# A change to a kernel

A Trainium2 kernel in Tile. Each change is traced through the code before it is run; then its result is given, and at the end why.

## The inputs

From the reference program:

~~~python
D_MODEL = 1024
BATCH = 1
SEQ = 256
DEPTH = 1
N_MEM = 256
CONV_CH = D_MODEL
CONV_WIDTH = 31
N_HEADS = 8
HEAD_DIM = D_MODEL // N_HEADS
ATTN_W = N_HEADS * HEAD_DIM
IDX_HEADS = 8
IDX_DIM = 64
TOPK_MAX = 256
Q_BLOCK = 128
X_HEADS = 4
X_HEAD_DIM = 128
X_W = X_HEADS * X_HEAD_DIM
D_FF = 4 * D_MODEL
EPS = 1e-6
IN_SIZES = (CONV_CH, CONV_CH, ATTN_W, ATTN_W, ATTN_W, IDX_HEADS * IDX_DIM, IDX_DIM, IDX_HEADS, D_MODEL, D_MODEL)
IN_WIDTH = sum(IN_SIZES)
kernel_name = "hybrid_conformer_dsa_gated_block"
_drawn_inputs = setup_inputs
def setup_inputs(seed: int = 0) -> dict:
    key = jax.random.key(seed)
    ks = jax.random.split(key, 24)
    f32 = jnp.float32
    def w(k, shape, fan_in):
        return jax.random.normal(k, shape, f32) * (fan_in ** -0.5)
    def gain(k, shape):
        return 1.0 + 0.02 * jax.random.normal(k, shape, f32)
    def bias(k, shape):
        return 0.02 * jax.random.normal(k, shape, f32)
    return {
        "x": jax.random.normal(ks[0], (BATCH, SEQ, D_MODEL), f32),
        "mem": jax.random.normal(ks[1], (BATCH, N_MEM, D_MODEL), f32),
        "norm_mix_g": gain(ks[2], (DEPTH, D_MODEL)),
        "w_in": w(ks[3], (DEPTH, D_MODEL, IN_WIDTH), D_MODEL),
        "b_gate": bias(ks[4], (DEPTH, 2 * D_MODEL)),
        "conv_w": w(ks[5], (DEPTH, CONV_WIDTH, CONV_CH), CONV_WIDTH),
        "conv_b": bias(ks[6], (DEPTH, CONV_CH)),
        "conv_ln_g": gain(ks[7], (DEPTH, CONV_CH)),
        "conv_ln_b": bias(ks[8], (DEPTH, CONV_CH)),
        "w_conv_out": w(ks[9], (DEPTH, CONV_CH, D_MODEL), CONV_CH),
        "w_attn_out": w(ks[10], (DEPTH, ATTN_W, D_MODEL), ATTN_W),
        "w_mix_out": w(ks[11], (DEPTH, D_MODEL, D_MODEL), D_MODEL),
        "norm_x_g": gain(ks[12], (DEPTH, D_MODEL)),
        "norm_mem_g": gain(ks[13], (DEPTH, D_MODEL)),
        "wx_q": w(ks[14], (DEPTH, D_MODEL, X_W), D_MODEL),
        "wx_kv": w(ks[15], (DEPTH, D_MODEL, 2 * X_W), D_MODEL),
        "wx_o": w(ks[16], (DEPTH, X_W, D_MODEL), X_W),
        "norm_ffn_g": gain(ks[17], (DEPTH, D_MODEL)),
        "w_ff1": w(ks[18], (DEPTH, D_MODEL, D_FF), D_MODEL),
        "w_ff2": w(ks[19], (DEPTH, D_FF, D_MODEL), D_FF),
        "norm_final_g": gain(ks[20], (D_MODEL,)),
    }
def setup_inputs(seed=0):
    import zlib
    import numpy as np
    out = dict(_drawn_inputs(seed))
    spreads = {}
    factors = {'norm_mix_g': 3.263,
     'b_gate': 8.0,
     'conv_b': 3.866,
     'conv_ln_g': 7.228,
     'conv_ln_b': 8.0,
     'norm_x_g': 8.0,
     'norm_mem_g': 8.0,
     'norm_ffn_g': 9.772,
     'norm_final_g': 8.86}
    for name, (base, spread) in spreads.items():
        noise = np.random.default_rng([zlib.crc32(name.encode()), seed]).standard_normal(out[name].shape)
        drawn = base * np.exp(spread * noise) if base else spread * noise
        out[name] = __import__('jax').numpy.asarray(drawn.astype(out[name].dtype))
    for name, factor in factors.items():
        out[name] = (out[name] * factor).astype(out[name].dtype)
    return out
~~~

## The kernel

This version passes the check below.

~~~python
from contextlib import ExitStack
import concourse.bass as bass
import concourse.tile as tile
from concourse import mybir
from concourse.masks import make_identity
from concourse._compat import with_exitstack
F32 = mybir.dt.float32
F32R = mybir.dt.float32r
BF16 = mybir.dt.bfloat16
AF = mybir.ActivationFunctionType
ALU = mybir.AluOpType
AX = mybir.AxisListType
PSUM = bass.MemoryType.PSUM
P = 128
D = 1024
S = 256
KT = D // P
EPS = 1e-6
TAPS = 31
NH = 8
HD = 128
XH = 4
K_TOP = 64
IDX_SCALE = float((8 ** -0.5) * (64 ** -0.5))
ATT_SCALE = float(HD ** -0.5)
NEG_FILL = -1.0e38
NEG_TAKEN = -3.4e38
NEG_BIAS = -1.0e30
STREAM = (
    [("conv", i) for i in range(4)]
    + [("qi", i) for i in range(2)]
    + [("ki", 0)]
    + [("conv", i) for i in range(4, 8)]
    + [("gc", i) for i in range(4)]
    + [("ga", i) for i in range(4)]
    + [("v", i) for i in range(4)]
    + [(n, i) for i in range(4) for n in ("q", "k")]
    + [("xk", i) for i in range(2)]
    + [("ao", i) for i in range(4)]
    + [("co", i) for i in range(4)]
    + [("mix", i) for i in range(4)]
    + [("xq", i) for i in range(2)]
    + [("xv", i) for i in range(2)]
    + [("xo", i) for i in range(2)]
    + [("f1", 0)]
    + [(n, i) for i in range(15) for n, i in (("f1", i + 1), ("f2", i))]
    + [("f2", 15)]
)
INDEX = {c: n for n, c in enumerate(c for c in STREAM if c[0] != "ki")}
NK = 136
N_CHUNK = KT * S
class Counted:
    def __init__(self, engine, price):
        self.engine, self.price, self.total = engine, price, 0.0
    def __getattr__(self, name):
        fn = getattr(self.engine, name)
        def call(*args, **kwargs):
            out = kwargs["out"] if "out" in kwargs else args[0]
            n = 1
            for d in out.shape[1:]:
                n *= d
            self.total += self.price(n, args, kwargs)
            return fn(*args, **kwargs)
        return call
def pe_price(n, args, kwargs):
    return n / 2.4 * (1 if args[1].dtype == F32R else 4) + 3
def dve_price(n, args, kwargs):
    return (n + 70) / 0.96
@with_exitstack
def block_kernel(ctx, tc, x, xt, mem, memt, wst, wki, vecs, convw, out):
    nc = tc.nc
    ctx.enter_context(tc.manual_schedule())
    pe = Counted(nc.tensor, pe_price)
    dve = Counted(nc.vector, dve_price)
    act = nc.scalar.activation
    cst = ctx.enter_context(tc.tile_pool(name="cst", bufs=1))
    big = ctx.enter_context(tc.tile_pool(name="big", bufs=1))
    raws = ctx.enter_context(tc.tile_pool(name="raws", bufs=3))
    highs = ctx.enter_context(tc.tile_pool(name="highs", bufs=3))
    lows = ctx.enter_context(tc.tile_pool(name="lows", bufs=3))
    work = ctx.enter_context(tc.tile_pool(name="work", bufs=2))
    small = ctx.enter_context(tc.tile_pool(name="small", bufs=4))
    psum = ctx.enter_context(tc.tile_pool(name="psum", bufs=2, space=PSUM))
    def t8(name, dt=F32, shape=(P, KT, S)):
        return big.tile(list(shape), dt, tag="t8", bufs=12, name=name)
    def w2(name, dt=F32, shape=(P, 512)):
        return work.tile(list(shape), dt, tag="w2", bufs=8, name=name)
    def bank(tag, bufs, name):
        return psum.tile([P, 512], F32, tag=tag, bufs=bufs, name=name)
    def ps_mm(name):
        return bank("mm", 2, name)
    def ps_acc(name):
        return bank("acc", 4, name)
    def ps_aux(name):
        return bank("aux", 2, name)
    loaded, prepared = {}, {}
    nload = [0]
    split_jobs = []
    low_jobs = []
    def load():
        if nload[0] >= len(STREAM):
            return
        key = STREAM[nload[0]]
        raw = raws.tile([P, N_CHUNK], F32, tag="raw", name=f"raw{nload[0]}")
        hi = highs.tile([P, N_CHUNK], F32R, tag="hi", name=f"hi{nload[0]}")
        lo = lows.tile([P, N_CHUNK], F32R, tag="lo", name=f"lo{nload[0]}")
        n = KT * NK if key[0] == "ki" else N_CHUNK
        src = wki if key[0] == "ki" else wst[INDEX[key]]
        parts = 2 if nload[0] < 2 else 1
        for q in range(parts):
            ns = slice(q * n // parts, (q + 1) * n // parts)
            nc.sync.dma_start(raw[:, ns], src[:, ns])
        nload[0] += 1
        prepared[key] = (hi, lo)
        for q in range(2):
            split_jobs.append((raw, hi, lo, slice(q * n // 2, (q + 1) * n // 2), q))
    def split_high():
        if split_jobs:
            raw, hi, lo, ns, q = split_jobs.pop(0)
            act(hi[:, ns], raw[:, ns], AF.Copy)
            low_jobs.append((raw, hi, lo, ns, q))
    def split_low():
        if low_jobs:
            raw, hi, lo, ns, q = low_jobs.pop(0)
            dve.tensor_tensor(out=lo[:, ns], in0=raw[:, ns], in1=hi[:, ns].bitcast(F32), op=ALU.subtract)
            if q == 1:
                load()
    def weights(kind, i, kt):
        hi, lo = prepared.pop((kind, i))
        n = KT * NK if kind == "ki" else N_CHUNK
        return (
            hi[:, :n].rearrange("p (k n) -> p k n", k=kt),
            lo[:, :n].rearrange("p (k n) -> p k n", k=kt),
        )
    chains, fill = [], []
    def tick():
        split_low()
        split_high()
        for c in list(chains):
            if next(c, "end") == "end":
                chains.remove(c)
        while fill and dve.total < pe.total:
            fill.pop(0)()
        dve.total = max(dve.total, pe.total - 2000)
    def finish(chain):
        while chain in chains:
            tick()
    def start(gen):
        chains.append(gen)
        return gen
    def split(hi, lo, src):
        act(hi, src, AF.Copy)
        dve.tensor_tensor(out=lo, in0=src, in1=hi.bitcast(F32), op=ALU.subtract)
    def mm3(ps, ah, al, bh, bl, start, stop):
        pe.matmul(ps, ah, bh, start=start, stop=False)
        pe.matmul(ps, ah, bl, start=False, stop=False)
        pe.matmul(ps, al, bh, start=False, stop=stop)
    def tile_b(ps, w, ct, x2, nkt=KT):
        cs = slice(ct * P, ct * P + P)
        for kt in range(nkt):
            mm3(ps[:, :S], w[0][:, kt, cs], w[1][:, kt, cs], x2[0][:, kt, :], x2[1][:, kt, :], kt == 0, kt == nkt - 1)
    def form_b(kind, i, x2, after):
        w = weights(kind, i, KT)
        for ct in range(2):
            ps = ps_mm(f"ps_{kind}{i}{ct}")
            tile_b(ps, w, ct, x2)
            after(2 * i + ct, ps[:, :S])
            tick()
    def copy_to(dst):
        return lambda ct, ps: act(dst[:, ct, :], ps, AF.Copy)
    x_rm = t8("x_rm", F32, (P, 2, D))
    for rb in range(2):
        nc.sync.dma_start(x_rm[:, rb, :], x[rb * P : (rb + 1) * P, :])
    vec = cst.tile([P, 80], F32, name="vec")
    nc.gpsimd.dma_start(vec, vecs)
    bgc, bga, cvb, lng, lnb, g_mix, g_mem, g_x, g_ffn, g_out = (vec[:, 8 * j : 8 * j + 8] for j in range(10))
    cw = cst.tile([P, KT, TAPS], F32, name="cw")
    load()
    load()
    load()
    nc.sync.dma_start(cw, convw.rearrange("p (k t) -> p k t", k=KT))
    zero = w2("zero")
    nc.vector.memset(zero, 0.0)
    zero_r = cst.tile([P, 512], F32R, name="zero_r")
    nc.vector.tensor_copy(zero_r, zero)
    ident = cst.tile([P, P], F32, name="ident")
    make_identity(nc, ident)
    half = cst.tile([P, 2], F32, name="half")
    nc.gpsimd.memset(half, -0.5)
    onesd = cst.tile([P, 2], F32, name="onesd")
    nc.gpsimd.memset(onesd, 1.0 / D)
    kiz = cst.tile([P, 2, S], F32, name="kiz")
    nc.gpsimd.memset(kiz, 0.0)
    ps = ps_aux("ps_warm")
    for j in range(16):
        nc.tensor.matmul(ps, zero_r[:, :P], zero_r, start=True, stop=True)
    def power(ms, name):
        rs = small.tile([P, 2], F32, tag="rs", name=f"rs_{name}")
        nc.gpsimd.tensor_tensor(out=rs, in0=ms, in1=half, op=ALU.pow)
        return rs
    def row_square(src, rb, ss):
        junk = w2(f"junk_{src.name if hasattr(src, 'name') else ''}{rb}", BF16, (P, D))
        act(junk, src[:, rb, :], AF.Square, accum_out=ss[:, rb : rb + 1])
    def mean(sums, name):
        ps = ps_aux(f"ps_{name}")
        for rb in range(2):
            pe.matmul(ps[:, 2 * rb : 2 * rb + 2], sums[:, rb * P : rb * P + P], onesd, start=True, stop=True)
        return ps[:, :4].rearrange("p (r t) -> p r t", r=2)[:, :, 0]
    def rsqrt(sums, name):
        ms = small.tile([P, 2], F32, tag="ms", name=f"ms_{name}")
        dve.tensor_scalar(ms, mean(sums, name), EPS, None, ALU.add)
        return power(ms, name)
    def spread(cols, name):
        ps = ps_aux(f"ps_{name}")
        for rb in range(2):
            pe.transpose(ps[:, rb * P : rb * P + P], cols[:, rb : rb + 1].to_broadcast([P, P]), ident)
        return ps[:, :S]
    def scaled_parts(hi, lo, src, gain):
        act(hi, src, AF.Copy, scale=gain)
        dve.scalar_tensor_tensor(out=lo, in0=src, scalar=gain, in1=hi.bitcast(F32), op0=ALU.mult, op1=ALU.subtract)
    n2 = t8("n_h", F32R), t8("n_l", F32R)
    ss = small.tile([P, 2], F32, tag="ss", name="ss_n")
    ptn = [ps_acc(f"pt_n{c}") for c in range(4)]
    for rb in range(2):
        row_square(x_rm, rb, ss)
        ms = small.tile([P, 1], F32, tag="ms1", name=f"ms_n{rb}")
        dve.tensor_scalar(ms, ss[:, rb : rb + 1], 1.0 / D, EPS, ALU.mult, ALU.add)
        rs = small.tile([P, 1], F32, tag="rs1", name=f"rs_n{rb}")
        nc.gpsimd.tensor_tensor(out=rs, in0=ms, in1=half[:, 0:1], op=ALU.pow)
        dve.tensor_scalar(x_rm[:, rb, :], x_rm[:, rb, :], rs[:, 0:1], None, ALU.mult)
        for kt in range(KT):
            pe.transpose(ptn[kt // 2][:, (kt % 2) * S + rb * P : (kt % 2) * S + rb * P + P],
                         x_rm[:, rb, kt * P : kt * P + P], ident)
        if rb == 0:
            split_high()
            split_low()
    for kt in range(KT):
        scaled_parts(n2[0][:, kt, :], n2[1][:, kt, :], ptn[kt // 2][:, (kt % 2) * S : (kt % 2) * S + S],
                     g_mix[:, kt : kt + 1])
        if kt == 3:
            split_high()
            split_low()
    split_high()
    pe.total = dve.total = 0.0
    mem2 = t8("mem_h", F32R), t8("mem_l", F32R)
    rs_m = cst.tile([P, 2], F32, name="rs_m")
    mrb = cst.tile([P, S], F32, name="mrb")
    def memory():
        mem_rm = t8("mem_rm", F32, (P, 2, D))
        mem_t = t8("mem_t")
        nc.sync.dma_start(mem_rm, mem.rearrange("(r p) d -> p r d", p=P))
        nc.sync.dma_start(mem_t, memt)
        yield
        yield
        yield
        ss = small.tile([P, 2], F32, tag="ss", name="ss_m")
        for rb in range(2):
            row_square(mem_rm, rb, ss)
            yield
        dve.tensor_scalar(ss, ss, 1.0 / D, EPS, ALU.mult, ALU.add)
        nc.gpsimd.tensor_tensor(out=rs_m, in0=ss, in1=half, op=ALU.pow)
        yield
        act(mrb, spread(rs_m, "mrb"), AF.Copy)
        for kt in range(KT):
            scaled_parts(mem2[0][:, kt, :], mem2[1][:, kt, :], mem_t[:, kt, :], g_mem[:, kt : kt + 1])
            yield
    u = t8("u")
    acc = t8("acc")
    usum = cst.tile([P, S], F32, tag="sums", bufs=2, name="usum")
    def tap(t, s):
        def go():
            j = TAPS - 1 - s
            if s == 0:
                dve.tensor_scalar(acc[:, t, :], u[:, t, :], cw[:, t, j : j + 1], cvb[:, t : t + 1], ALU.mult, ALU.add)
            else:
                dve.scalar_tensor_tensor(out=acc[:, t, s:], in0=u[:, t, : S - s], scalar=cw[:, t, j : j + 1],
                                         in1=acc[:, t, s:], op0=ALU.mult, op1=ALU.add)
            if s == TAPS - 1 and t > 0:
                nc.gpsimd.tensor_tensor(out=usum, in0=acc[:, 0, :] if t == 1 else usum, in1=acc[:, t, :], op=ALU.add)
        return go
    def conv_in(i):
        w = weights("conv", i, KT)
        psg = ps_mm(f"ps_convg{i}")
        tile_b(psg, w, 1, n2)
        sg = w2(f"sg{i}", F32, (P, S))
        act(sg, psg[:, :S], AF.Sigmoid)
        tick()
        psa = ps_mm(f"ps_conva{i}")
        tile_b(psa, w, 0, n2)
        dve.tensor_tensor(out=u[:, i, :], in0=psa[:, :S], in1=sg, op=ALU.mult)
        for s in range(TAPS):
            fill.append(tap(i, s))
        tick()
    for i in range(4):
        conv_in(i)
        if i == 1:
            start(memory())
    qi_t = t8("qi_t", F32, (P, 4, S))
    for i in range(2):
        form_b("qi", i, n2, copy_to(qi_t))
    wk = weights("ki", 0, KT)
    ps = ps_mm("ps_ki")
    tile_b(ps, wk, 0, n2)
    for j in range(2):
        act(kiz[j * 64 : j * 64 + 64, j, :], ps[j * 64 : j * 64 + 64, :S], AF.Copy)
    tick()
    wi = cst.tile([P, 2, 8], F32, name="wi")
    for rb in range(2):
        ps = ps_aux(f"ps_wi{rb}")
        rows = slice(rb * P, rb * P + P)
        for kt in range(KT):
            mm3(ps[:, :8], n2[0][:, kt, rows], n2[1][:, kt, rows], wk[0][:, kt, P:NK], wk[1][:, kt, P:NK],
                kt == 0, kt == KT - 1)
        dve.tensor_scalar(wi[:, rb, :], ps[:, :8], IDX_SCALE, None, ALU.mult)
    tick()
    bias = [cst.tile([P, P * (qb + 1)], F32, name=f"bias{qb}") for qb in range(2)]
    def causal(t, qb, value):
        tail = t[:, qb * P :]
        nc.gpsimd.affine_select(out=tail, in_=tail, pattern=[[-1, P]], compare_op=ALU.is_ge, fill=value,
                                base=0, channel_multiplier=1)
    def choose(qb, score):
        def turn(r):
            def go():
                m8 = small.tile([P, 8], F32, tag="m8", name=f"m8_{qb}_{r}")
                dve.max(out=m8, in_=score)
                dve.match_replace(out=score, in_to_replace=m8, in_values=score, imm_value=NEG_TAKEN)
            return go
        def mask():
            dve.tensor_scalar(bias[qb], score, -3.3e38, NEG_BIAS, ALU.is_gt, ALU.mult)
            causal(bias[qb], qb, NEG_BIAS)
        return [turn(r) for r in range(K_TOP // 8)] + [mask]
    def index_scores():
        for qb in range(2):
            nk = P * (qb + 1)
            score = cst.tile([P, nk], F32, name=f"score{qb}")
            for hp in range(4):
                ps = ps_acc(f"ps_idx{qb}{hp}").rearrange("p (j n) -> p j n", j=2)
                pe.matmul(ps[:, :, :nk], qi_t[:, hp, qb * P : qb * P + P], kiz[:, :, :nk], start=True, stop=True)
                rl = w2(f"rl{qb}{hp}", F32, (P, 2, S))
                act(rl[:, :, :nk], ps[:, :, :nk], AF.Relu)
                yield
                for j in range(2):
                    h = 2 * hp + j
                    if h == 0:
                        dve.tensor_scalar(score, rl[:, j, :nk], wi[:, qb, 0:1], None, ALU.mult)
                    else:
                        dve.scalar_tensor_tensor(out=score, in0=rl[:, j, :nk], scalar=wi[:, qb, h : h + 1], in1=score,
                                                 op0=ALU.mult, op1=ALU.add)
            causal(score, qb, NEG_FILL)
            yield
            fill[:0] = choose(qb, score)
    start(index_scores())
    for i in range(4, 8):
        conv_in(i)
    gc_t, ga_t = t8("gc_t"), t8("ga_t")
    for kind, dst, b in (("gc", gc_t, bgc), ("ga", ga_t, bga)):
        for i in range(4):
            form_b(kind, i, n2,
                   lambda ct, ps: act(dst[:, ct, :], ps, AF.Sigmoid, bias=b[:, ct : ct + 1]))
    def form_a(kind, hf, x2, dst, scale):
        accs = [ps_acc(f"ps_{kind}{hf}{rb}") for rb in range(2)]
        for kq in range(2):
            wh, wl = weights(kind, 2 * hf + kq, 4)
            for rb in range(2):
                rows = slice(rb * P, rb * P + P)
                for k in range(4):
                    kt = kq * 4 + k
                    mm3(accs[rb], x2[0][:, kt, rows], x2[1][:, kt, rows], wh[:, k, :], wl[:, k, :],
                        kt == 0, kt == KT - 1)
                if kq == 1:
                    act(dst[:, rb, hf * 512 : hf * 512 + 512], accs[rb], AF.Copy, scale=scale[rb])
                tick()
    v_rm = t8("v_rm", F32, (P, 2, D))
    for hf in range(2):
        form_a("v", hf, n2, v_rm, (1.0, 1.0))
    o2 = t8("o_h", F32R), t8("o_l", F32R)
    parts = (slice(0, P), slice(P, 3 * P))
    def head(h, q, k):
        yield
        ps = ps_aux(f"ps_s{h}")
        pe.matmul(ps[:, 0:P], q[:, 0:P], k[:, 0:P], start=True, stop=True)
        pe.matmul(ps[:, P : 3 * P], q[:, P:S], k, start=True, stop=True)
        t = w2(f"att_t{h}", F32, (P, 3 * P))
        mx = small.tile([P, 2], F32, tag="mx", name=f"mx{h}")
        sm = small.tile([P, 2], F32, tag="sm", name=f"sm{h}")
        for qb in range(2):
            dve.tensor_tensor_reduce(out=t[:, parts[qb]], in0=ps[:, parts[qb]], in1=bias[qb], scale=1.0,
                                     scalar=-3.0e38, op0=ALU.add, op1=ALU.max, accum_out=mx[:, qb : qb + 1])
        dve.tensor_scalar(mx, mx, -ATT_SCALE, None, ALU.mult)
        yield
        p = w2(f"att_p{h}", F32, (P, 3 * P))
        for qb in range(2):
            act(p[:, parts[qb]], t[:, parts[qb]], AF.Exp, bias=mx[:, qb : qb + 1], scale=ATT_SCALE,
                accum_out=sm[:, qb : qb + 1])
        yield
        dve.reciprocal(sm, sm)
        for qb in range(2):
            dve.tensor_scalar(p[:, parts[qb]], p[:, parts[qb]], sm[:, qb : qb + 1], None, ALU.mult)
        yield
        pt = ps_aux(f"ps_pt{h}")
        for j in range(3):
            pe.transpose(pt[:, j * P : j * P + P], p[:, j * P : j * P + P], ident)
        ptr = w2(f"ptr{h}", F32, (P, 3 * P))
        act(ptr, pt[:, : 3 * P], AF.Copy)
        yield
        po = ps_acc(f"ps_o{h}")
        hs = slice(h * HD, h * HD + HD)
        pe.matmul(po[:, 0:P], v_rm[:, 0, hs], ptr[:, 0:P], start=True, stop=True)
        pe.matmul(po[:, P:S], v_rm[:, 0, hs], ptr[:, P : 2 * P], start=True, stop=False)
        pe.matmul(po[:, P:S], v_rm[:, 1, hs], ptr[:, 2 * P : 3 * P], start=False, stop=True)
        split(o2[0][:, h, :], o2[1][:, h, :], po[:, :S])
    def qk(name):
        return big.tile([P, 2, S], F32, tag="qk", bufs=4, name=name)
    for i in range(4):
        q, k = qk(f"q{i}"), qk(f"k{i}")
        form_b("q", i, n2, lambda ct, ps: act(q[:, ct % 2, :], ps, AF.Copy))
        def after_k(ct, ps):
            act(k[:, ct % 2, :], ps, AF.Copy)
            start(head(ct, q[:, ct % 2, :], k[:, ct % 2, :]))
        form_b("k", i, n2, after_k)
    kv = t8("kv", F32, (P, 2, XH * S))
    kx = kv[:, 0, :].rearrange("p (h n) -> p h n", h=XH)
    vx = kv[:, 1, :].rearrange("p (r n) -> p r n", r=2)
    for i in range(2):
        form_b("xk", i, mem2,
               lambda ct, ps: dve.tensor_tensor(out=kx[:, ct, :], in0=ps, in1=mrb, op=ALU.mult))
    while chains:
        tick()
    h_t = t8("h_t")
    nc.sync.dma_start(h_t, xt)
    u2 = t8("u_h", F32R), t8("u_l", F32R)
    def layer_norm():
        mu = small.tile([P, 2], F32, tag="mu", name="mu")
        dve.tensor_copy(mu, mean(usum, "mu"))
        mub = spread(mu, "mub").unsqueeze(1).to_broadcast([P, 2, S])
        vs = w2("vs", F32, (P, 2, S))
        for c in range(4):
            cs = slice(2 * c, 2 * c + 2)
            dve.tensor_tensor(out=acc[:, cs, :], in0=acc[:, cs, :], in1=mub, op=ALU.subtract)
            if c == 0:
                act(vs, acc[:, cs, :], AF.Square)
            else:
                sq = w2(f"sq_vr{c}", F32, (P, 2, S))
                act(sq, acc[:, cs, :], AF.Square)
                dve.tensor_tensor(out=vs, in0=vs, in1=sq, op=ALU.add)
            if c % 2 == 1:
                yield
        dve.tensor_tensor(out=vs[:, 0, :], in0=vs[:, 0, :], in1=vs[:, 1, :], op=ALU.add)
        rs = rsqrt(vs[:, 0, :], "vr")
        yield
        rsb = spread(rs, "rsb").unsqueeze(1).to_broadcast([P, 2, S])
        for c in range(4):
            cs = slice(2 * c, 2 * c + 2)
            dve.tensor_tensor(out=acc[:, cs, :], in0=acc[:, cs, :], in1=rsb, op=ALU.mult)
            for t in (2 * c, 2 * c + 1):
                act(acc[:, t, :], acc[:, t, :], AF.Silu, scale=lng[:, t : t + 1], bias=lnb[:, t : t + 1])
            split(u2[0][:, cs, :], u2[1][:, cs, :], acc[:, cs, :])
            if c % 2 == 1:
                yield
    ln = []
    def attn_out(ct, ps):
        dve.tensor_tensor(out=ga_t[:, ct, :], in0=ps, in1=ga_t[:, ct, :], op=ALU.mult)
        if not fill and not ln:
            ln.append(start(layer_norm()))
    for i in range(4):
        form_b("ao", i, o2, attn_out)
    while fill:
        fill.pop(0)()
    if not ln:
        ln.append(start(layer_norm()))
    finish(ln[0])
    m2 = t8("mix_h", F32R), t8("mix_l", F32R)
    def gated(ct, ps):
        dve.tensor_tensor(out=gc_t[:, ct, :], in0=ps, in1=gc_t[:, ct, :], op=ALU.mult)
        dve.tensor_tensor(out=gc_t[:, ct, :], in0=gc_t[:, ct, :], in1=ga_t[:, ct, :], op=ALU.add)
        split(m2[0][:, ct, :], m2[1][:, ct, :], gc_t[:, ct, :])
    for i in range(4):
        form_b("co", i, u2, gated)
    def residual(x2, g, sums):
        def go(ct, ps):
            dve.tensor_tensor(out=h_t[:, ct, :], in0=ps, in1=h_t[:, ct, :], op=ALU.add)
            scaled_parts(x2[0][:, ct, :], x2[1][:, ct, :], h_t[:, ct, :], g[:, ct : ct + 1])
            add_square(sums, ct)
        return go
    def add_square(sums, ct):
        if ct == 0:
            act(sums, h_t[:, ct, :], AF.Square)
        else:
            sq = w2(f"sq{nload[0]}_{ct}", F32, (P, S))
            act(sq, h_t[:, ct, :], AF.Square)
            dve.tensor_tensor(out=sums, in0=sums, in1=sq, op=ALU.add)
    c2 = t8("cx_h", F32R), t8("cx_l", F32R)
    cx_s = cst.tile([P, S], F32, tag="sums", bufs=2, name="cx_s")
    for i in range(4):
        form_b("mix", i, m2, residual(c2, g_x, cx_s))
    sc = small.tile([P, 2], F32, tag="sc", name="sc")
    nsc = small.tile([P, 2], F32, tag="nsc", name="nsc")
    ox2 = t8("ox_h", F32R, (P, XH, S)), t8("ox_l", F32R, (P, XH, S))
    qx = t8("qx", F32, (P, XH, S))
    def cross_scale():
        rs = rsqrt(cx_s, "cx")
        yield
        dve.tensor_scalar(sc, rs, ATT_SCALE, None, ALU.mult)
        dve.tensor_scalar(nsc, rs, -ATT_SCALE, None, ALU.mult)
    def cross_head(h):
        yield
        ps = ps_acc(f"ps_xs{h}").rearrange("p (r n) -> p r n", r=2)
        for rb in range(2):
            pe.matmul(ps[:, rb, :], qx[:, h, rb * P : rb * P + P], kx[:, h, :], start=True, stop=True)
        mx = small.tile([P, 2], F32, tag="mx", name=f"xmx{h}")
        dve.tensor_reduce(out=mx, in_=ps, axis=AX.X, op=ALU.max)
        dve.tensor_tensor(out=mx, in0=mx, in1=nsc, op=ALU.mult)
        sm = small.tile([P, 2], F32, tag="sm", name=f"xsm{h}")
        p = w2(f"xp{h}", F32, (P, 2, S))
        for rb in range(2):
            act(p[:, rb, :], ps[:, rb, :], AF.Exp, bias=mx[:, rb : rb + 1], scale=sc[:, rb : rb + 1],
                accum_out=sm[:, rb : rb + 1])
        yield
        dve.reciprocal(sm, sm)
        for rb in range(2):
            dve.tensor_scalar(p[:, rb, :], p[:, rb, :], sm[:, rb : rb + 1], None, ALU.mult)
        yield
        pt = ps_aux(f"ps_xpt{h}").rearrange("p (k n) -> p k n", k=2)
        for rb in range(2):
            for kb in range(2):
                pe.transpose(pt[:, kb, rb * P : rb * P + P], p[:, rb, kb * P : kb * P + P], ident)
        ptr = w2(f"xptr{h}", F32, (P, 2, S))
        act(ptr, pt, AF.Copy)
        yield
        while not values_ready:
            yield
        po = ps_aux(f"ps_xo{h}")
        for kb in range(2):
            pe.matmul(po[:, :S], vx[:, kb, h * HD : h * HD + HD], ptr[:, kb, :], start=kb == 0, stop=kb == 1)
        split(ox2[0][:, h, :], ox2[1][:, h, :], po[:, :S])
    values_ready = []
    heads = []
    def after_xq(ct, ps):
        act(qx[:, ct, :], ps, AF.Copy)
        heads.append(start(cross_head(ct)))
    start(cross_scale())
    for i in range(2):
        form_b("xq", i, c2, after_xq)
    form_a("xv", 0, mem2, vx, (rs_m[:, 0:1], rs_m[:, 1:2]))
    values_ready.append(True)
    finish(heads[1])
    def open_banks(name):
        banks = [ps_acc(f"ps_{name}{c}") for c in range(4)]
        for b in banks:
            pe.matmul(b, zero_r[:, :P], zero_r, start=True, stop=False)
        return [banks[ct // 2][:, (ct % 2) * S : (ct % 2) * S + S] for ct in range(KT)]
    def form_c(w, dst, x2, ks, last=False, after=None):
        for ct in range(KT):
            cs = slice(ct * P, ct * P + P)
            for k in range(2):
                mm3(dst[ct], w[0][:, k, cs], w[1][:, k, cs], x2[0][:, ks + k, :], x2[1][:, ks + k, :],
                    False, last and k == 1 and ct % 2 == 1)
            if after is not None and ct % 2 == 1:
                after(ct - 1, dst[ct - 1])
                after(ct, dst[ct])
            if ct % 4 == 3:
                tick()
    f2 = t8("ff_h", F32R), t8("ff_l", F32R)
    ff_s = cst.tile([P, S], F32, tag="sums", bufs=2, name="ff_s")
    dst = open_banks("xo")
    form_c(weights("xo", 0, 2), dst, ox2, 0)
    finish(heads[3])
    form_c(weights("xo", 1, 2), dst, ox2, 2, True, residual(f2, g_ffn, ff_s))
    r2b = cst.tile([P, S], F32, name="r2b")
    def ff_scale():
        yield
        rs = rsqrt(ff_s, "ff")
        yield
        r2 = small.tile([P, 2], F32, tag="r2", name="r2")
        dve.tensor_tensor(out=r2, in0=rs, in1=rs, op=ALU.mult)
        yield
        act(r2b, spread(r2, "r2b"), AF.Copy)
    start(ff_scale())
    def ff1(c):
        sh = w2(f"fsh{c}", F32R, (P, 2, S))
        sl = w2(f"fsl{c}", F32R, (P, 2, S))
        def after(ct, ps):
            t = w2(f"ft{ct}", F32, (P, S))
            act(t, ps, AF.Relu)
            dve.tensor_tensor(out=t, in0=t, in1=t, op=ALU.mult)
            split(sh[:, ct % 2, :], sl[:, ct % 2, :], t)
        form_b("f1", c, f2, after)
        return sh, sl
    prev = ff1(0)
    dst = open_banks("ff")
    fin_s = cst.tile([P, S], F32, tag="sums", bufs=2, name="fin_s")
    def last_residual(ct, ps):
        t = w2(f"fin{ct}", F32, (P, S))
        dve.tensor_tensor(out=t, in0=ps, in1=r2b, op=ALU.mult)
        dve.tensor_tensor(out=h_t[:, ct, :], in0=h_t[:, ct, :], in1=t, op=ALU.add)
        add_square(fin_s, ct)
    for c in range(16):
        nxt = ff1(c + 1) if c < 15 else None
        form_c(weights("f2", c, 2), dst, prev, 0, c == 15, last_residual if c == 15 else None)
        prev = nxt
    rb = spread(rsqrt(fin_s, "fin"), "finb")
    for kt in range(KT):
        dve.scalar_tensor_tensor(out=h_t[:, kt, :], in0=h_t[:, kt, :], scalar=g_out[:, kt : kt + 1], in1=rb,
                                 op0=ALU.mult, op1=ALU.mult)
        if kt % 2 == 1:
            nc.sync.dma_start(out[:, kt - 1 : kt + 1, :], h_t[:, kt - 1 : kt + 1, :])
def _stream(np, w):
    w_in = w["w_in"]
    a, g, q, k, v, qi = (w_in[:, o : o + n] for o, n in
                         ((0, D), (D, D), (2 * D, D), (3 * D, D), (4 * D, D), (5 * D, 512)))
    gc, ga = w_in[:, 5704 : 5704 + D], w_in[:, 6728 : 6728 + D]
    def cols(m, i):
        return m[:, i * 256 : i * 256 + 256].reshape(KT, P, 256)
    def quarter(m, i, nkt):
        hf, kq = divmod(i, nkt // 4)
        return m[kq * 512 : kq * 512 + 512, hf * 512 : hf * 512 + 512].reshape(4, P, 512)
    out = np.empty((len(INDEX), P, KT * S), np.float32)
    for (kind, i), n in INDEX.items():
        if kind == "conv":
            c = np.concatenate([a[:, i * P : i * P + P], g[:, i * P : i * P + P]], 1).reshape(KT, P, 256)
        elif kind == "v":
            c = quarter(v, i, 8)
        elif kind == "xv":
            c = quarter(w["wx_kv"][:, 512:], i, 8)
        elif kind == "xo":
            c = w["wx_o"][i * 256 : i * 256 + 256].reshape(2, P, D)
        elif kind == "f2":
            c = w["w_ff2"][i * 256 : i * 256 + 256].reshape(2, P, D)
        else:
            m = {"qi": qi, "q": q, "k": k, "gc": gc, "ga": ga, "ao": w["w_attn_out"], "co": w["w_conv_out"], "mix": w["w_mix_out"],
                 "xk": w["wx_kv"][:, :512], "xq": w["wx_q"], "f1": w["w_ff1"]}[kind]
            c = cols(m, i)
        out[n] = c.transpose(1, 0, 2).reshape(P, KT * S)
    ki, wi = w_in[:, 5632:5696], w_in[:, 5696:5704]
    ki = np.concatenate([ki, ki, wi], 1).reshape(KT, P, NK).transpose(1, 0, 2).reshape(P, KT * NK)
    return out, np.ascontiguousarray(ki)
def kernel(**inputs):
    import numpy as np
    import concourse.bacc as bacc
    from concourse.bass_utils import run_bass_kernel_spmd
    w = {n: np.asarray(a) for n, a in inputs.items()}
    w = {n: (a[0] if n != "norm_final_g" else a) for n, a in w.items()}
    wst, wki = _stream(np, w)
    def cols(v):
        return v.reshape(-1, P).T
    def feature_major(m):
        return np.ascontiguousarray(m.reshape(S, KT, P).transpose(2, 1, 0))
    vecs = np.ascontiguousarray(np.concatenate([cols(w[n]) for n in (
        "b_gate", "conv_b", "conv_ln_g", "conv_ln_b", "norm_mix_g", "norm_mem_g", "norm_x_g", "norm_ffn_g",
        "norm_final_g")], 1))
    convw = np.ascontiguousarray(w["conv_w"].reshape(TAPS, KT, P).transpose(2, 1, 0).reshape(P, KT * TAPS))
    arrays = {"x": np.ascontiguousarray(w["x"]), "xt": feature_major(w["x"]),
              "mem": np.ascontiguousarray(w["mem"]), "memt": feature_major(w["mem"]), "wst": wst, "wki": wki,
              "vecs": vecs, "convw": convw}
    nc = bacc.Bacc("TRN2", target_bir_lowering=False, num_devices=1)
    args = [nc.dram_tensor(f"in_{n}_dram", a.shape, mybir.dt.from_np(a.dtype), kind="ExternalInput").ap()
            for n, a in arrays.items()]
    args.append(nc.dram_tensor("out_0_dram", (P, KT, S), F32, kind="ExternalOutput").ap())
    with tile.TileContext(nc) as tc:
        block_kernel(tc, *args)
    r = run_bass_kernel_spmd(nc, [{f"in_{n}_dram": a for n, a in arrays.items()}], core_ids=[0])
    out = np.asarray(r.results[0]["out_0_dram"])
    return np.ascontiguousarray(out.transpose(2, 1, 0)).reshape(1, S, D)
~~~

## The check

Each version is built for the chip and then run in the instruction-level simulator with its race detector on. The run must end, and the outputs must be finite and agree with the reference within bounds. A version can fail by a data race, a semaphore race, a deadlock, NaN or inf, wrong values, a read of memory that it has not written, or a refusal by the build. The simulator fills memory that was never written with NaN and refuses most reads of bytes that still belong to an earlier tile. Tile gives a tile its slot at its first write; tiles of one tag take their slots in the order in which the code first writes them, while other ready work may be reordered; a deadlock over slots is found when the kernel is built.

## Change 1, to the kernel above

~~~diff
--- before.py
+++ after.py
@@ -47,7 +47,9 @@
     + [("f2", 15)]
 )
 INDEX = {c: n for n, c in enumerate(c for c in STREAM if c[0] != "ki")}
-NK = 136
+BY_DMA = {("gc", i) for i in range(4)} | {("ga", i) for i in range(4)} | {("v", 1), ("v", 3)} | {
+    (n, i) for n in "qk" for i in range(4)}
+NK = 72
 N_CHUNK = KT * S
 class Counted:
     def __init__(self, engine, price):
@@ -65,7 +67,8 @@
 def pe_price(n, args, kwargs):
     return n / 2.4 * (1 if args[1].dtype == F32R else 4) + 3
 def dve_price(n, args, kwargs):
-    return (n + 70) / 0.96
+    pointer = any(isinstance(a, bass.AP) and a.shape[-1] == 1 for a in list(args[2:]) + list(kwargs.values()))
+    return n / 0.96 + (125 if pointer else 70)
 @with_exitstack
 def block_kernel(ctx, tc, x, xt, mem, memt, wst, wki, vecs, convw, out):
     nc = tc.nc
@@ -100,31 +103,43 @@
     def load():
         if nload[0] >= len(STREAM):
             return
-        key = STREAM[nload[0]]
-        raw = raws.tile([P, N_CHUNK], F32, tag="raw", name=f"raw{nload[0]}")
-        hi = highs.tile([P, N_CHUNK], F32R, tag="hi", name=f"hi{nload[0]}")
-        lo = lows.tile([P, N_CHUNK], F32R, tag="lo", name=f"lo{nload[0]}")
+        c = nload[0]
+        nload[0] += 1
+        key = STREAM[c]
+        raw = raws.tile([P, N_CHUNK], F32, tag="raw", name=f"raw{c}")
+        hi = highs.tile([P, N_CHUNK], F32R, tag="hi", name=f"hi{c}")
+        lo = lows.tile([P, N_CHUNK], F32R, tag="lo", name=f"lo{c}")
         n = KT * NK if key[0] == "ki" else N_CHUNK
         src = wki if key[0] == "ki" else wst[INDEX[key]]
-        parts = 2 if nload[0] < 2 else 1
+        parts = 2 if c < 2 else 1
         for q in range(parts):
             ns = slice(q * n // parts, (q + 1) * n // parts)
             nc.sync.dma_start(raw[:, ns], src[:, ns])
-        nload[0] += 1
         prepared[key] = (hi, lo)
-        for q in range(2):
-            split_jobs.append((raw, hi, lo, slice(q * n // 2, (q + 1) * n // 2), q))
-    def split_high():
-        if split_jobs:
-            raw, hi, lo, ns, q = split_jobs.pop(0)
-            act(hi[:, ns], raw[:, ns], AF.Copy)
-            low_jobs.append((raw, hi, lo, ns, q))
-    def split_low():
-        if low_jobs:
-            raw, hi, lo, ns, q = low_jobs.pop(0)
+        if key in BY_DMA:
+            split_jobs.append(lambda: by_dma(raw, hi, lo))
+            split_jobs.append(lambda: act(hi, raw, AF.Copy))
+        else:
+            for q in range(2):
+                split_jobs.append(lambda ns=slice(q * n // 2, (q + 1) * n // 2), q=q: by_vector(raw, hi, lo, ns, q))
+    def by_dma(raw, hi, lo):
+        act(lo, raw, AF.Copy, scale=-1.0)
+        nc.gpsimd.dma_start(lo, raw.bitcast(F32R), accum_op=ALU.add)
+        low_jobs.append(lambda: None)
+        low_jobs.append(load)
+    def by_vector(raw, hi, lo, ns, q):
+        act(hi[:, ns], raw[:, ns], AF.Copy)
+        def low():
             dve.tensor_tensor(out=lo[:, ns], in0=raw[:, ns], in1=hi[:, ns].bitcast(F32), op=ALU.subtract)
             if q == 1:
                 load()
+        low_jobs.append(low)
+    def split_high():
+        if split_jobs:
+            split_jobs.pop(0)()
+    def split_low():
+        if low_jobs:
+            low_jobs.pop(0)()
     def weights(kind, i, kt):
         hi, lo = prepared.pop((kind, i))
         n = KT * NK if kind == "ki" else N_CHUNK
@@ -132,7 +147,7 @@
             hi[:, :n].rearrange("p (k n) -> p k n", k=kt),
             lo[:, :n].rearrange("p (k n) -> p k n", k=kt),
         )
-    chains, fill = [], []
+    chains, fill, turn = [], [], [0]
     def tick():
         split_low()
         split_high()
@@ -140,8 +155,14 @@
             if next(c, "end") == "end":
                 chains.remove(c)
         while fill and dve.total < pe.total:
-            fill.pop(0)()
+            fill_one()
         dve.total = max(dve.total, pe.total - 2000)
+    def fill_one():
+        q = fill[turn[0] % min(2, len(fill))]
+        turn[0] += 1
+        q.pop(0)()
+        if not q:
+            fill.remove(q)
     def finish(chain):
         while chain in chains:
             tick()
@@ -156,7 +177,8 @@
         pe.matmul(ps, ah, bl, start=False, stop=False)
         pe.matmul(ps, al, bh, start=False, stop=stop)
     def tile_b(ps, w, ct, x2, nkt=KT):
-        cs = slice(ct * P, ct * P + P)
+        cs = slice(ct * P, min(ct * P + P, w[0].shape[2]))
+        ps = ps[: cs.stop - cs.start]
         for kt in range(nkt):
             mm3(ps[:, :S], w[0][:, kt, cs], w[1][:, kt, cs], x2[0][:, kt, :], x2[1][:, kt, :], kt == 0, kt == nkt - 1)
     def form_b(kind, i, x2, after):
@@ -267,6 +289,7 @@
     u = t8("u")
     acc = t8("acc")
     usum = cst.tile([P, S], F32, tag="sums", bufs=2, name="usum")
+    done = []
     def tap(t, s):
         def go():
             j = TAPS - 1 - s
@@ -275,8 +298,11 @@
             else:
                 dve.scalar_tensor_tensor(out=acc[:, t, s:], in0=u[:, t, : S - s], scalar=cw[:, t, j : j + 1],
                                          in1=acc[:, t, s:], op0=ALU.mult, op1=ALU.add)
-            if s == TAPS - 1 and t > 0:
-                nc.gpsimd.tensor_tensor(out=usum, in0=acc[:, 0, :] if t == 1 else usum, in1=acc[:, t, :], op=ALU.add)
+            if s == TAPS - 1:
+                done.append(t)
+                if len(done) > 1:
+                    nc.gpsimd.tensor_tensor(out=usum, in0=usum if len(done) > 2 else acc[:, done[0], :],
+                                            in1=acc[:, t, :], op=ALU.add)
         return go
     def conv_in(i):
         w = weights("conv", i, KT)
@@ -288,8 +314,7 @@
         psa = ps_mm(f"ps_conva{i}")
         tile_b(psa, w, 0, n2)
         dve.tensor_tensor(out=u[:, i, :], in0=psa[:, :S], in1=sg, op=ALU.mult)
-        for s in range(TAPS):
-            fill.append(tap(i, s))
+        fill.append([tap(i, s) for s in range(TAPS)])
         tick()
     for i in range(4):
         conv_in(i)
@@ -302,17 +327,15 @@
     ps = ps_mm("ps_ki")
     tile_b(ps, wk, 0, n2)
     for j in range(2):
-        act(kiz[j * 64 : j * 64 + 64, j, :], ps[j * 64 : j * 64 + 64, :S], AF.Copy)
+        act(kiz[j * 64 : j * 64 + 64, j, :], ps[:64, :S], AF.Copy)
+    wi_t = w2("wi_t", F32, (P, S))
+    act(wi_t[64:NK, :], ps[64:NK, :S], AF.Copy, scale=IDX_SCALE)
     tick()
     wi = cst.tile([P, 2, 8], F32, name="wi")
+    ps = ps_aux("ps_wi")
     for rb in range(2):
-        ps = ps_aux(f"ps_wi{rb}")
-        rows = slice(rb * P, rb * P + P)
-        for kt in range(KT):
-            mm3(ps[:, :8], n2[0][:, kt, rows], n2[1][:, kt, rows], wk[0][:, kt, P:NK], wk[1][:, kt, P:NK],
-                kt == 0, kt == KT - 1)
-        dve.tensor_scalar(wi[:, rb, :], ps[:, :8], IDX_SCALE, None, ALU.mult)
-    tick()
+        pe.transpose(ps[:, rb * 8 : rb * 8 + 8], wi_t[64:NK, rb * P : rb * P + P], ident[64:NK, 64:NK])
+    dve.tensor_copy(wi, ps[:, :16].rearrange("p (r h) -> p r h", r=2))
     bias = [cst.tile([P, P * (qb + 1)], F32, name=f"bias{qb}") for qb in range(2)]
     def causal(t, qb, value):
         tail = t[:, qb * P :]
@@ -348,7 +371,7 @@
                                                  op0=ALU.mult, op1=ALU.add)
             causal(score, qb, NEG_FILL)
             yield
-            fill[:0] = choose(qb, score)
+            fill.insert(0, choose(qb, score))
     start(index_scores())
     for i in range(4, 8):
         conv_in(i)
@@ -395,7 +418,7 @@
         yield
         dve.reciprocal(sm, sm)
         for qb in range(2):
-            dve.tensor_scalar(p[:, parts[qb]], p[:, parts[qb]], sm[:, qb : qb + 1], None, ALU.mult)
+            act(p[:, parts[qb]], p[:, parts[qb]], AF.Copy, scale=sm[:, qb : qb + 1])
         yield
         pt = ps_aux(f"ps_pt{h}")
         for j in range(3):
@@ -423,7 +446,7 @@
     vx = kv[:, 1, :].rearrange("p (r n) -> p r n", r=2)
     for i in range(2):
         form_b("xk", i, mem2,
-               lambda ct, ps: dve.tensor_tensor(out=kx[:, ct, :], in0=ps, in1=mrb, op=ALU.mult))
+               copy_to(kx))
     while chains:
         tick()
     h_t = t8("h_t")
@@ -465,7 +488,7 @@
     for i in range(4):
         form_b("ao", i, o2, attn_out)
     while fill:
-        fill.pop(0)()
+        fill_one()
     if not ln:
         ln.append(start(layer_norm()))
     finish(ln[0])
@@ -476,33 +499,45 @@
         split(m2[0][:, ct, :], m2[1][:, ct, :], gc_t[:, ct, :])
     for i in range(4):
         form_b("co", i, u2, gated)
-    def residual(x2, g, sums):
+    def residual(x2, g):
         def go(ct, ps):
             dve.tensor_tensor(out=h_t[:, ct, :], in0=ps, in1=h_t[:, ct, :], op=ALU.add)
             scaled_parts(x2[0][:, ct, :], x2[1][:, ct, :], h_t[:, ct, :], g[:, ct : ct + 1])
-            add_square(sums, ct)
         return go
-    def add_square(sums, ct):
-        if ct == 0:
-            act(sums, h_t[:, ct, :], AF.Square)
+    def add_square(sums, cts, name):
+        src = h_t[:, cts : cts + 2, :]
+        if cts == 0:
+            act(sums, src, AF.Square)
         else:
-            sq = w2(f"sq{nload[0]}_{ct}", F32, (P, S))
-            act(sq, h_t[:, ct, :], AF.Square)
+            sq = w2(f"sq_{name}{cts}", F32, (P, 2, S))
+            act(sq, src, AF.Square)
             dve.tensor_tensor(out=sums, in0=sums, in1=sq, op=ALU.add)
+    def add_squares(name):
+        sums = w2(f"sums_{name}", F32, (P, 2, S))
+        for cts in range(0, KT, 2):
+            add_square(sums, cts, name)
+            if cts == 2 and name == "cx":
+                yield
+        dve.tensor_tensor(out=sums[:, 0, :], in0=sums[:, 0, :], in1=sums[:, 1, :], op=ALU.add)
+        squares[name] = rsqrt(sums[:, 0, :], name)
+    squares = {}
+    dve.tensor_tensor(out=kx, in0=kx, in1=mrb.unsqueeze(1).to_broadcast([P, XH, S]), op=ALU.mult)
     c2 = t8("cx_h", F32R), t8("cx_l", F32R)
-    cx_s = cst.tile([P, S], F32, tag="sums", bufs=2, name="cx_s")
     for i in range(4):
-        form_b("mix", i, m2, residual(c2, g_x, cx_s))
+        form_b("mix", i, m2, residual(c2, g_x))
     sc = small.tile([P, 2], F32, tag="sc", name="sc")
     nsc = small.tile([P, 2], F32, tag="nsc", name="nsc")
     ox2 = t8("ox_h", F32R, (P, XH, S)), t8("ox_l", F32R, (P, XH, S))
     qx = t8("qx", F32, (P, XH, S))
     def cross_scale():
-        rs = rsqrt(cx_s, "cx")
-        yield
+        yield from add_squares("cx")
+        yield
+        rs = squares["cx"]
         dve.tensor_scalar(sc, rs, ATT_SCALE, None, ALU.mult)
         dve.tensor_scalar(nsc, rs, -ATT_SCALE, None, ALU.mult)
     def cross_head(h):
+        yield
+        yield
         yield
         ps = ps_acc(f"ps_xs{h}").rearrange("p (r n) -> p r n", r=2)
         for rb in range(2):
@@ -544,10 +579,12 @@
     form_a("xv", 0, mem2, vx, (rs_m[:, 0:1], rs_m[:, 1:2]))
     values_ready.append(True)
     finish(heads[1])
+    banks_of = {}
     def open_banks(name):
         banks = [ps_acc(f"ps_{name}{c}") for c in range(4)]
         for b in banks:
             pe.matmul(b, zero_r[:, :P], zero_r, start=True, stop=False)
+        banks_of.update({ct: banks[ct // 2].rearrange("p (j n) -> p j n", j=2) for ct in range(KT)})
         return [banks[ct // 2][:, (ct % 2) * S : (ct % 2) * S + S] for ct in range(KT)]
     def form_c(w, dst, x2, ks, last=False, after=None):
         for ct in range(KT):
@@ -561,49 +598,62 @@
             if ct % 4 == 3:
                 tick()
     f2 = t8("ff_h", F32R), t8("ff_l", F32R)
-    ff_s = cst.tile([P, S], F32, tag="sums", bufs=2, name="ff_s")
     dst = open_banks("xo")
     form_c(weights("xo", 0, 2), dst, ox2, 0)
     finish(heads[3])
-    form_c(weights("xo", 1, 2), dst, ox2, 2, True, residual(f2, g_ffn, ff_s))
+    form_c(weights("xo", 1, 2), dst, ox2, 2, True, residual(f2, g_ffn))
     r2b = cst.tile([P, S], F32, name="r2b")
     def ff_scale():
-        yield
-        rs = rsqrt(ff_s, "ff")
-        yield
+        yield from add_squares("ff")
+        yield
+        rs = squares["ff"]
         r2 = small.tile([P, 2], F32, tag="r2", name="r2")
         dve.tensor_tensor(out=r2, in0=rs, in1=rs, op=ALU.mult)
-        yield
         act(r2b, spread(r2, "r2b"), AF.Copy)
+        scaled.append(True)
+    scaled = []
     start(ff_scale())
+    def activation(ps, ct, sh, sl):
+        t = w2(f"ft{ct}", F32, (P, S))
+        act(t, ps, AF.Relu)
+        yield
+        while not scaled:
+            yield
+        t2 = w2(f"ft2{ct}", F32, (P, S))
+        dve.tensor_tensor(out=t2, in0=t, in1=r2b, op=ALU.mult)
+        dve.tensor_tensor(out=t, in0=t2, in1=t, op=ALU.mult)
+        split(sh, sl, t)
     def ff1(c):
         sh = w2(f"fsh{c}", F32R, (P, 2, S))
         sl = w2(f"fsl{c}", F32R, (P, 2, S))
-        def after(ct, ps):
-            t = w2(f"ft{ct}", F32, (P, S))
-            act(t, ps, AF.Relu)
-            dve.tensor_tensor(out=t, in0=t, in1=t, op=ALU.mult)
-            split(sh[:, ct % 2, :], sl[:, ct % 2, :], t)
-        form_b("f1", c, f2, after)
-        return sh, sl
+        jobs = []
+        form_b("f1", c, f2, lambda ct, ps: jobs.append(
+            start(activation(ps, ct, sh[:, ct % 2, :], sl[:, ct % 2, :]))))
+        return sh, sl, jobs
     prev = ff1(0)
     dst = open_banks("ff")
-    fin_s = cst.tile([P, S], F32, tag="sums", bufs=2, name="fin_s")
+    fin_s = t8("fin_s", F32, (P, 2, S))
+    hg = t8("hg")
     def last_residual(ct, ps):
-        t = w2(f"fin{ct}", F32, (P, S))
-        dve.tensor_tensor(out=t, in0=ps, in1=r2b, op=ALU.mult)
-        dve.tensor_tensor(out=h_t[:, ct, :], in0=h_t[:, ct, :], in1=t, op=ALU.add)
-        add_square(fin_s, ct)
+        if ct % 2 == 0:
+            return
+        cs = slice(ct - 1, ct + 1)
+        dve.tensor_tensor(out=h_t[:, cs, :], in0=banks_of[ct], in1=h_t[:, cs, :], op=ALU.add)
+        add_square(fin_s, ct - 1, "fin")
+        for t in (ct - 1, ct):
+            act(hg[:, t, :], h_t[:, t, :], AF.Copy, scale=g_out[:, t : t + 1])
     for c in range(16):
         nxt = ff1(c + 1) if c < 15 else None
+        for job in prev[2]:
+            finish(job)
         form_c(weights("f2", c, 2), dst, prev, 0, c == 15, last_residual if c == 15 else None)
         prev = nxt
-    rb = spread(rsqrt(fin_s, "fin"), "finb")
-    for kt in range(KT):
-        dve.scalar_tensor_tensor(out=h_t[:, kt, :], in0=h_t[:, kt, :], scalar=g_out[:, kt : kt + 1], in1=rb,
-                                 op0=ALU.mult, op1=ALU.mult)
-        if kt % 2 == 1:
-            nc.sync.dma_start(out[:, kt - 1 : kt + 1, :], h_t[:, kt - 1 : kt + 1, :])
+    dve.tensor_tensor(out=fin_s[:, 0, :], in0=fin_s[:, 0, :], in1=fin_s[:, 1, :], op=ALU.add)
+    rb = spread(rsqrt(fin_s[:, 0, :], "fin"), "finb").unsqueeze(1).to_broadcast([P, 2, S])
+    for c in range(4):
+        cs = slice(2 * c, 2 * c + 2)
+        dve.tensor_tensor(out=hg[:, cs, :], in0=hg[:, cs, :], in1=rb, op=ALU.mult)
+        nc.sync.dma_start(out[:, cs, :], hg[:, cs, :])
 def _stream(np, w):
     w_in = w["w_in"]
     a, g, q, k, v, qi = (w_in[:, o : o + n] for o, n in
@@ -632,7 +682,7 @@
             c = cols(m, i)
         out[n] = c.transpose(1, 0, 2).reshape(P, KT * S)
     ki, wi = w_in[:, 5632:5696], w_in[:, 5696:5704]
-    ki = np.concatenate([ki, ki, wi], 1).reshape(KT, P, NK).transpose(1, 0, 2).reshape(P, KT * NK)
+    ki = np.concatenate([ki, wi], 1).reshape(KT, P, NK).transpose(1, 0, 2).reshape(P, KT * NK)
     return out, np.ascontiguousarray(ki)
 def kernel(**inputs):
     import numpy as np
~~~

### Trace

1. Inventory, in diff order.
- `BY_DMA` and `NK = 72`: the ki chunk shrinks to 8·72 = 576 columns.
- `dve_price`: alters only the pacing of `fill`.
- `load`, `by_dma`, `by_vector`, `split_high`, `split_low`: the split of tags `raw`, `hi`, `lo` (3 slots each); some chunks get `lo` by an accumulating DMA.
- `fill` becomes a list of queues with `fill_one`.
- `tile_b` limits its columns to the weight width and its PSUM partitions.
- `done` and `usum`; `conv_in` appends one queue per channel tile.
- ki: `kiz` copied from `ps[:64]`, new `wi_t` (tag w2), two transposes into one aux bank; one `tick()` goes.
- `choose` inserted as a queue; the softmax scaling of `p` moves to ScalarE; xk is copied and scaled by `mrb` later.
- Squares gathered in pairs (`sums_*` in w2); `cross_head` yields twice more; `banks_of`.
- ff1 becomes chains named `activation` with `r2b` applied; `fin_s` and `hg` in t8; the final loop is in pairs; `_stream` packs ki once.

2. Late binding in `load`. Do the queued lambdas see the right chunk? `raw`, `hi`, `lo` are locals of that call, and `ns=..., q=q` are bound as defaults. This closes.

3. `by_dma`: `act(lo, raw, AF.Copy, scale=-1.0)` puts minus the rounded weight in `lo`, then `nc.gpsimd.dma_start(lo, raw.bitcast(F32R), accum_op=ALU.add)` adds raw. The DMA page of the Trainium skill ties accumulation and casts to GpSimd, which is the issuer. Both read `raw`, and the later load into that slot is a Tile dependency. The result is raw minus rounded raw. It holds.

4. Cadence of the split. How many ticks does a chunk need, and how many does each consumer give? One `tick()` runs one `split_low()` and then one `split_high()`. Both kinds of chunk have two high jobs and two low jobs, so a chunk needs two ticks in steady state.

Prologue: three loads queue chunks 0, 1, 2. At `rb == 0`: high c0q0, low c0q0. At `kt == 3`: high c0q1, low c0q1, and `load()` brings chunk 3. The last `split_high()` does high c1q0.

State at the start of conv 0: chunk 0 complete, only the high part of c1q0 done.

5. First trips. `conv_in(0)` ticks twice. Tick one: low c1q0, high c1q1. Tick two: low c1q1 with load of chunk 4, high c2q0. So at the start of conv 1, chunk 1 is complete and c2q0 is high only. The same state recurs for chunk k: k complete, the high of (k+1)q0 done. There is no spare tick. conv 1, 2, 3 (chunks 1 to 3) and qi 0, 1 (chunks 4, 5, with a tick per `ct`) keep it.

At ki (chunk 6): chunk 6 is complete, and c7q0 has its high part.

6. ki in the changed text. After `tile_b(ps, wk, 0, n2)` come the copies, `wi_t`, one `tick()`, then `wi`, the transposes and `dve.tensor_copy(wi, ...)`. The old second `tick()` after the `wi` loop is a removed line. Does anything else advance the split before conv 4? `start(index_scores())` only does `chains.append(gen)`; `causal` and `choose` are only defined there; `conv_in` starts with `weights(...)`, `ps_mm`, `tile_b`. No tick lies between.

7. State after that single tick: `split_low` did low c7q0, writing `lo[:, 0:1024]`; `split_high` did `hi[:, 1024:2048]` of c7q1 and queued its low. So `lo7[:, 1024:2048]` has no write yet. STREAM[7] is `("conv", 4)`, a vector-split chunk, so no DMA filled it.

8. The consumer: `conv_in(4)` calls `tile_b(psg, w, 1, n2)` with `kt` 0 to 7. `w[1][:, kt, cs]` covers columns kt·256 + 128 to kt·256 + 255. For kt = 0 to 3 that is below 1024 and written. For kt = 4 it is 1152 to 1279, inside the missing half. `mm3` issues `pe.matmul(ps, al, bh, ...)` with that slice, before the `tick()` after `act(sg, ...)` that would issue low c7q1. Tile derives dependencies from code order, so the later write becomes a write after this read and cannot feed it.

9. What do those bytes hold? `lo` has three slots; chunk 7's tile takes its slot at the write of c7q0, over an earlier chunk's tile, by rotation chunk 4's. The second half still carries that tile's data. The simulator refuses such a read. The lag then persists: at chunk 8 again only half of `lo` would be ready.

10. Could a build failure come earlier? ki operands: `ps[:72]` with `cs` = 0 to 72 gives 72 output partitions. `kiz[64:128]` reads `ps[:64]`; start partitions 0 and 64 are quadrant starts. `wi_t[64:72]` is written before its transpose, and identity and input both start at partition 64. Eight columns per rb land in separate parts of one bank, and neither transpose accumulates. Legal.

11. Slots. In the feed-forward loop w2 holds `fsh`, `fsl` of c and c+1 plus two `ft` and two `ft2`: eight of eight. `ft2` of the first tile is dead before the second needs one, and `fsh`, `fsl` of c die in `form_c`. `ps_mm` banks are read by Relu in the very next tick. t8 near the end holds `h_t`, `ff_h`, `ff_l`, `fin_s`, `hg`, well under 12. No cycle appears.

12. Remaining values. `t2 * t` gives relu² times `r2b`, after which `last_residual` adds directly: the same value. `kx` is scaled by `mrb` before `cross_head` reads it. `scaled` is filled by a chain that every `tick()` also advances, so that loop ends. `usum` starts from `done[0]` once two tiles are done. `hg` and `h_t` are separate tiles. All consistent.

13. Weighing. The missing tick is certain on every schedule, since the first half of the pipeline has no slack and the unwritten half is read by the first conv 4 matmuls with kt ≥ 4. Wrong values would be its consequence if the read were allowed, but the refused read is met first. The forecast is a read of bytes this tile has not written, still an earlier tile's.

Verdict before the run: it reads memory that it has not written, or goes out of bounds (chance of passing: 4 in 100).

### Result

The version read memory that it had not written, or went out of bounds.

~~~text
RuntimeError: Attempt to read data for sbuf tensor lo7_473 (id: 60) accessed memory that's potentially conflicting with
  - lo4_261 (line 111, id: 46)
~~~

## Trying a fix

Steps 6 to 9 found this: `lo7_473` is chunk 7, `("conv", 4)`, and `lo4_261` is the earlier tenant of its slot, as step 9 named. The repair supplies ki's second `tick()` after the `wi` copy. Every other chunk's consumer still gives two.

~~~diff
--- before.py
+++ after.py
@@ -337,4 +337,5 @@
         pe.transpose(ps[:, rb * 8 : rb * 8 + 8], wi_t[64:NK, rb * P : rb * P + P], ident[64:NK, 64:NK])
     dve.tensor_copy(wi, ps[:, :16].rearrange("p (r h) -> p r h", r=2))
+    tick()
     bias = [cst.tile([P, P * (qb + 1)], F32, name=f"bias{qb}") for qb in range(2)]
     def causal(t, qb, value):
~~~

The added tick issues the low part of c7q1 and the high part of c8q0 before `conv_in(4)`, so chunk 7 is whole and later chunks keep that state. It also moves all later splitting one tick earlier, which could tighten the three `hi` slots, but the passing version had this lead. The run stopped before the accumulating DMA's values could be compared, so a hidden precision fault remains possible. A pass is likely. Chance of passing: 85 in 100.

The patched version passed the check.

The pass confirms that ki's lost `tick()` was the fault. The patch cures it: low c7q1 is issued before `conv_in(4)`. The same call also loads the next chunk, issues high c8q0 and advances the open chains, as it did before change 1. It gives up only the change's removal of that call. The run also passed the accumulating DMA's values, which the forecast had left open, though the patched version was not run on a chip. `weights` still hands out tiles without checking that their jobs were issued, and could be mended there.

## Why change 1 failed

The checker's refusal of bytes of an earlier tile decides the case. Before change 1, the second `tick()` at ki protected the read; `weights` checked nothing.

A chip would be harmed too: by the code's order no instruction fills that half before the read, so for `kt` 4 to 7 the correction term multiplies low parts of a qi weight. The size of that error was not measured.

The trace in hindsight. The forecast was right. Steps 5 to 8 decided it and hold: the zero-slack cadence, the lost tick, and the read of columns 1152 to 1279. Step 9's slot holds too, as the message shows. The patched version keeps the ki transposes of step 10, the slot use of step 11 and the values of step 12, so its pass settles those doubts in the simulator only. The trace named no second fault, and the runs showed none.

To carry over. When a change removes a call that advances a software pipeline, or alters how many jobs a stage queues, count the issued jobs against the next consumer's read range, since a write issued after the read in code order cannot feed it.
